# A change to a kernel

A Trainium2 kernel in raw Bass. Each change is traced through the code before it is run; then its result is given, and at the end why.

## The inputs

From the reference program:

~~~python
D_MODEL = 1024
BATCH = 1
SEQ = 256
DEPTH = 2
MEM_LEN = 256
HEAD_DIM = 64
EPS = 1e-6
A_WIDTH = D_MODEL // 2
A_HEADS = A_WIDTH // HEAD_DIM
MOBA_BLOCK = 256
MOBA_TOPK = 3
MOBA_QCHUNK = 64
B_HEADS = 4
B_VW = D_MODEL // 4
B_DV = B_VW // B_HEADS
B_DK = B_DV // 2
B_KW = B_HEADS * B_DK
GATE_RANK = 16
GATE_TEMP = 16.0
GLA_CHUNK = 64
M_WIDTH = D_MODEL // 4
M_HEADS = 4
M_DH = M_WIDTH // M_HEADS
IN_SPLITS = (A_WIDTH, A_WIDTH, A_WIDTH, A_WIDTH,
             B_KW, B_KW, B_VW, B_VW, GATE_RANK,
             M_WIDTH, M_WIDTH)
IN_PROJ = sum(IN_SPLITS)
CHUNK = 64
N_MIXERS = 2
D_FF = 256 * ((8 * D_MODEL // 3 + 255) // 256)
RMS_EPS = 1e-6
L2_EPS = 1e-6
SC_WIDTH = 3
GDN_HEAD_DIM = 128
GDN_K_HEADS = D_MODEL // 128
GDN_V_HEADS = 2 * GDN_K_HEADS
GDN_KEY_DIM = GDN_K_HEADS * GDN_HEAD_DIM
GDN_VAL_DIM = GDN_V_HEADS * GDN_HEAD_DIM
GDN_CONV_WIDTH = 4
GDN_CONV_DIM = 2 * GDN_KEY_DIM + GDN_VAL_DIM
GDN_IN_DIM = GDN_CONV_DIM + GDN_VAL_DIM + 2 * GDN_V_HEADS
def setup_inputs(seed=0):
    out = dict(first_inputs(seed))
    for name, value in second_inputs(seed + 1).items():
        if name != "x":
            out[name + "_2"] = value
    return out
def setup_inputs(seed=0):
    import zlib
    import numpy as np
    out = dict(_drawn_inputs(seed))
    spreads = {}
    factors = {'g_q_moba': 8.0,
     'g_k_moba': 8.0,
     'b_gate_up': 2.892,
     'g_gla_out': 5.729,
     'g_mem': 8.0,
     'g_q_mem': 8.0,
     'g_k_mem': 8.0,
     'gdn_dt_bias_2': 64.0,
     'gdn_norm_w_2': 35.909,
     'gdn_a_log_2': 8.0}
    for name, (base, spread) in spreads.items():
        noise = np.random.default_rng([zlib.crc32(name.encode()), seed]).standard_normal(out[name].shape)
        drawn = base * np.exp(spread * noise) if base else spread * noise
        out[name] = __import__('jax').numpy.asarray(drawn.astype(out[name].dtype))
    for name, factor in factors.items():
        out[name] = (out[name] * factor).astype(out[name].dtype)
    return out
~~~

## The kernel

This version passes the check below. Parts that the changes do not touch are left out, as marked.

~~~python
import math
import numpy as np
import concourse.bass as bass
from concourse import mybir
from contextlib import ExitStack
F32 = mybir.dt.float32
F32R = mybir.dt.float32r
BF16 = mybir.dt.bfloat16
U8 = mybir.dt.uint8
ACT = mybir.ActivationFunctionType
ALU = mybir.AluOpType
AX = mybir.AxisListType
P = 128
T = 256
TT = T // P
D = 1024
KT = D // P
EPS = 1e-6
RING = 4
SLOT = 2048
LEAD = 2
class Chain:
    def __init__(self, eng, sem):
        self.eng, self.sem, self.n = eng, sem, 0
    def mark(self, ins):
        self.n += 1
        ins.then_inc(self.sem, 1)
    def sync(self):
        self.eng.wait_ge(self.sem, self.n)
    def __call__(self, ins):
        self.mark(ins)
        self.sync()
class Signal:
    def __init__(self, sem, base):
        self.sem, self.base = sem, base
    def __call__(self, n):
        return self.sem, self.base + n
class Net:
# ... lines 39 to 91 left out
    def x_in(self, n):
        return self.x_halves[n - 1], 16
    def columns(self, ap, width=P, side=0):
        n, row = ap.shape[0], self.next_row[side]
        for at in range(0, P, width):
            self.row_loads[side == 2].append((self.rows[row:row + n, side, at:at + width], ap))
        self.next_row[side] += n
        assert self.next_row[side] <= P
        return self.cols[:, side, row:row + n]
    def vectors(self, name, l, width=P, side=0):
        if name not in self.booked:
            m = self.dram[name]
            self.booked[name] = self.columns(m.rearrange("l (k p) -> (l k) p", p=width), width, side)
        n = self.booked[name].shape[1] // self.dram[name].shape[0]
        return self.booked[name][:, l * n:(l + 1) * n]
    def sb(self, name, shape, dt=F32):
        t = self.ctx.enter_context(self.nc.sbuf_tensor(self.prefix + name, shape, dt))
        size = {BF16: 2, U8: 1}.get(dt, 4) * math.prod(shape[1:])
        if size % 64:
            self.ctx.enter_context(self.nc.sbuf_tensor(self.prefix + name + "_end", [P, 64 - size % 64], U8))
        return t
    def scratch_dram(self, name, shape):
        return self.nc.dram_tensor(name, shape, F32, kind="Internal").ap()
    def ps(self, name):
        return self.ctx.enter_context(self.nc.psum_tensor(name, [P, 512], F32))
    def shared_sem(self, name, total=0):
        if name not in self.shared:
            self.shared[name] = [self.sem(name), 0]
        sem, base = self.shared[name]
        self.shared[name][1] += total
        return Signal(sem, base)
    def sem(self, name):
        return self.ctx.enter_context(self.nc.semaphore(name))
class Walk:
    def __init__(self, net, eng, chain_sem=None):
        self.net, self.eng, self.u = net, eng, 0
        self.chain = Chain(eng, chain_sem) if chain_sem is not None else None
# ... lines 129 to 144 left out
    def split_hi(self, half=None, half_done=None):
        net, v, act = self.net, self.u, self.eng
        self.u += half != 0
        if v >= len(net.sizes):
            return
        n = net.sizes[v]
        part = slice(n // 2 if half == 1 else 0, n // 2 if half == 0 else n)
        act.wait_ge(net.raw_full[v % RING], 32 * (v // RING + 1))
        if v >= RING:
            act.wait_ge(net.unit_used, v - RING + 1)
        ins = act.activation(net.w_hi[:, v % RING, part], net.raw[:, v % RING, part], ACT.Copy)
        if half != 0:
            ins.then_inc(net.w_hi_ready, 1)
        elif half_done is not None:
            ins.then_inc(half_done, 1)
    def split_lo(self, half=None, half_ready=None, half_done=None):
        net, v, dve = self.net, self.u, self.eng
        self.u += half != 0
        if v >= len(net.sizes):
            return
        n = net.sizes[v]
        part = slice(n // 2 if half == 1 else 0, n // 2 if half == 0 else n)
        if half_ready is None:
            dve.wait_ge(net.w_hi_ready, v + 1)
        else:
            dve.wait_ge(*half_ready)
        ins = dve.tensor_tensor(net.w_lo[:, v % RING, part], net.raw[:, v % RING, part],
                                net.w_hi[:, v % RING, part].bitcast(F32), ALU.subtract)
        if half != 0:
            ins.then_inc(net.w_lo_ready, 1)
        elif half_done is not None:
            ins.then_inc(half_done, 1)
# ... lines 177 to 220 left out
    def first_units(self, pre, banks):
        net, pe = self.net, self.eng
        for tt in range(TT):
            for h in range(2):
                pe.wait_ge(*pre.lo(pre.groups.index((tt, h)) + 1))
                for q in range(2):
                    if pre.joined and (tt, h, q) == (0, 1, 1):
                        pre.turn(pe, 2)
                        pre.turn(pe, 3)
                    self.unit(net.x_hi, net.x_lo, 4 * h, 4, 512, banks, h == 0, h == 1, quarter=2 * tt + q,
                              ahead=h if tt == 0 else 0)
# ... lines 232 to 241 left out
                    mm = self.piece(u + n, x_hi, x_lo, k0, 2, 512, 2, tt, c, range(2), net.A[2 * tt + c][:, :],
                                    False, n == len(parts) - 1)
                    if n == len(parts) - 1 and (tt, c) != (1, 1):
                        mm.then_inc(post.bank_done.sem, 1)
                    if n == len(parts) - 1 and (tt, c) == (1, 0) and post.then is not None:
                        post.then.turn(pe, 0)
                        post.then.turn(pe, 1)
                if tt == 1:
                    mm.then_inc(net.unit_used, 1)
        self.u += len(parts)
class Pre:
    def __init__(self, net, name, g, before, x=None, x_hi=None, x_lo=None, root=True, direct=False):
        self.net, self.g = net, g
        self.x_ready, self.x_step, self.x_by = before
        self.joined = self.x_by == "tokens"
        if self.joined:
            self.groups = [(0, 0), (0, 1), (1, 0), (1, 1)]
        else:
            self.groups = [(0, 0), (1, 0), (0, 1), (1, 1)]
        self.turned = net.shared_sem("pre_turned", 4 if root else 0)
        self.gained = net.shared_sem("pre_gained", 4 if root and not direct else 0)
        self.hi = net.shared_sem("pre_x_hi", 0 if direct else 4 if root else KT)
        self.lo = net.shared_sem("pre_x_lo", 4 if root else KT)
        self.r_ready = net.shared_sem("pre_r", int(root))
        self.x = net.x if x is None else x
        self.x_hi = net.x_hi if x_hi is None else x_hi
        self.x_lo = net.x_lo if x_lo is None else x_lo
        self.banks = [net.G[0], net.G[1], net.M[0], net.M[1]]
    def part(self, m, n):
        tt, h = self.groups[n]
        return m[:, 4 * h:4 * h + 4, tt * P:(tt + 1) * P]
    def turn(self, pe, n):
        tt, h = self.groups[n]
        if self.joined:
            pe.wait_ge(*self.x_ready(n + 1))
        elif self.x_step:
            pe.wait_ge(*self.x_ready(self.x_step * (n // 2 + 1)))
        for k in range(4):
            mm = pe.transpose(self.banks[n][:, k * P:(k + 1) * P],
                              self.x[:, tt, (4 * h + k) * P:(4 * h + k + 1) * P], self.net.ident[:, :])
        mm.then_inc(self.turned.sem, 1)
    def pe(self, pe):
        for n in range(4):
            self.turn(pe, n)
    def columns(self, n):
        tt, h = self.groups[n]
        for k in range(4):
            at = 4 * h + k
            yield k, at, slice(tt * P, (tt + 1) * P), self.banks[n][:, k * P:(k + 1) * P], self.g[:, at:at + 1]
    def round_bank(self, act, n):
        act.wait_ge(*self.turned(n + 1))
        for k, at, tok, bank, g in self.columns(n):
            ins = act.activation(self.x_hi[:, at, tok], bank, ACT.Copy, scale=g)
        ins.then_inc(self.net.mem_rounded, 1)
    def rest_bank(self, dve, n):
        dve.wait_ge(self.net.mem_rounded, n + 1)
        for k, at, tok, bank, g in self.columns(n):
            ins = dve.scalar_tensor_tensor(out=self.x_lo[:, at, tok], in0=bank, scalar=g,
                                           in1=self.x_hi[:, at, tok].bitcast(F32), op0=ALU.mult, op1=ALU.subtract)
        ins.then_inc(self.lo.sem, 1)
    def kept_round(self, act, k, turned):
        act.activation(self.x_hi[:, k, :], turned[:, k, :], ACT.Copy, scale=self.g[:, k:k + 1]).then_inc(self.hi.sem, 1)
    def kept_rest(self, dve, k, turned):
        dve.wait_ge(*self.hi(k + 1))
        dve.scalar_tensor_tensor(out=self.x_lo[:, k, :], in0=turned[:, k, :], scalar=self.g[:, k:k + 1],
                                 in1=self.x_hi[:, k, :].bitcast(F32), op0=ALU.mult, op1=ALU.subtract)\
           .then_inc(self.lo.sem, 1)
    def round(self, w, n):
        w.eng.wait_ge(*self.gained(n + 1))
        w.eng.activation(self.part(self.x_hi, n), self.y(n), ACT.Copy).then_inc(self.hi.sem, 1)
    def act(self, w):
        for n in range(4):
            self.round(w, n)
    def y(self, n):
        return self.net.tmp[:, n % 2, :].rearrange("p (k t) -> p k t", k=4)
    def gain(self, dve, n):
        tt, h = self.groups[n]
        dve.wait_ge(*self.turned(n + 1))
        if n >= 2:
            dve.wait_ge(*self.lo(n - 1))
        dve.tensor_tensor(self.y(n), self.banks[n][:, :].rearrange("p (k t) -> p k t", k=4),
                          self.g[:, 4 * h:4 * h + 4].unsqueeze(2).to_broadcast([P, 4, P]), ALU.mult)           .then_inc(self.gained.sem, 1)
    def rest(self, dve, n):
        dve.wait_ge(*self.hi(n + 1))
        dve.tensor_tensor(self.part(self.x_lo, n), self.y(n), self.part(self.x_hi, n).bitcast(F32),
                          ALU.subtract).then_inc(self.lo.sem, 1)
    def dve(self, w):
        dve = w.eng
        for n in range(4):
            self.gain(dve, n)
            if n:
                self.rest(dve, n - 1)
        self.rest(dve, 3)
        dve.wait_ge(*self.lo(4))
    def act_r(self, w, r=None):
        act, net = w.eng, self.net
        for tt in range(TT):
            w.chain(act.activation(net.scratch[:, :], self.x[:, tt, :], ACT.Square,
                                   accum_out=net.ss[:, tt:tt + 1]))
        w.chain(act.activation(net.ss[:, :], net.ss[:, :], ACT.Ln, scale=1.0 / D, bias=EPS))
        if r is not None:
            act.activation(r[:, :], net.ss[:, :], ACT.Exp, scale=-0.5).then_inc(self.r_ready.sem, 1)
            act.wait_ge(*self.r_ready(1))
            return
        act.activation(net.r[:, :], net.ss[:, :], ACT.Exp, scale=-0.5).then_inc(self.r_ready.sem, 1)
class Post:
    def __init__(self, net, name, g_row, scale, brow_free):
        self.net, self.g_row, self.scale, self.brow_free = net, g_row, scale, brow_free
        self.then = None
        self.loaded = net.shared_sem("post_brow", 16)
        self.squared = net.shared_sem("post_squared", 4)
        self.half_split = net.shared_sem("post_half_split", 1)
        self.bank_done = net.shared_sem("post_bank", 3)
        self.r_ready = net.shared_sem("post_r", 2)
        self.scaled = net.shared_sem("post_scaled", 4)
        self.x_ready = net.shared_sem("post_x", 4)
    def pool(self, pool):
        if self.brow_free is not None:
            pool.wait_ge(*self.brow_free(4))
        pool.dma_start(self.net.brow[:, :], self.g_row.partition_broadcast(P)).then_inc(self.loaded.sem, 16)
    def squares(self, w, tt, c):
        act, net = w.eng, self.net
        if (tt, c) == (1, 1):
            act.wait_ge(net.unit_used, self.end)
        else:
            act.wait_ge(*self.bank_done(2 * tt + c + 1))
        act.activation(net.scratch[:, c * 512:(c + 1) * 512], net.A[2 * tt + c][:, :],
                       ACT.Square, accum_out=net.ss4[:, tt, c:c + 1]).then_inc(self.squared.sem, 1)
    def root(self, w, tt):
        act, net = w.eng, self.net
        act.wait_ge(*self.squared(2 * tt + 2))
        ss = net.post_ss[:, tt:tt + 1]
        w.chain(act.activation(ss, net.ss4[:, tt, 1:2], ACT.Copy, scale=1.0 / D, bias=EPS))
        w.chain(act.activation(ss, net.ss4[:, tt, 0:1], ACT.Ln, scale=1.0 / D, bias=ss))
        act.activation(net.post_r[:, tt:tt + 1], ss, ACT.Exp, scale=-0.5).then_inc(self.r_ready.sem, 1)
    def act(self, w):
        then = self.then
        w.split_hi()
        self.squares(w, 0, 0)
        w.split_hi(0, self.half_split.sem)
        self.squares(w, 0, 1)
        self.root(w, 0)
        w.split_hi(1)
        if then is not None:
            then.round(w, 0)
        self.squares(w, 1, 0)
        if then is not None:
            then.round(w, 1)
        self.squares(w, 1, 1)
        self.root(w, 1)
        if then is not None:
            then.round(w, 2)
            then.round(w, 3)
    def weigh(self, dve, tt, c):
        net, bank = self.net, self.net.A[2 * tt + c][:, :]
        dve.wait_ge(*self.squared(2 * tt + c + 1))
        dve.scalar_tensor_tensor(out=bank, in0=bank, scalar=self.scale, in1=net.brow[:, c * 512:(c + 1) * 512],
                                 op0=ALU.mult, op1=ALU.mult).then_inc(self.scaled.sem, 1)
    def add(self, dve, tt):
        net = self.net
        dve.wait_ge(*self.r_ready(tt + 1))
        dve.wait_ge(*self.scaled(2 * tt + 2))
        for c in range(2):
            cols = net.x[:, tt, c * 512:(c + 1) * 512]
            dve.scalar_tensor_tensor(out=cols, in0=net.A[2 * tt + c][:, :], scalar=net.post_r[:, tt:tt + 1],
                                     in1=cols, op0=ALU.mult, op1=ALU.add).then_inc(self.x_ready.sem, 1)
    def dve(self, w):
        dve, then = w.eng, self.then
        w.split_lo()
        w.split_lo(0, self.half_split(1))
        dve.wait_ge(*self.loaded(16))
        self.weigh(dve, 0, 0)
        self.weigh(dve, 0, 1)
        self.add(dve, 0)
        if then is not None:
            then.gain(dve, 0)
            then.gain(dve, 1)
            then.rest(dve, 0)
            then.rest(dve, 1)
        w.split_lo(1)
        self.weigh(dve, 1, 0)
        self.weigh(dve, 1, 1)
        self.add(dve, 1)
        if then is not None:
            then.gain(dve, 2)
            then.gain(dve, 3)
            then.rest(dve, 2)
            then.rest(dve, 3)
            dve.wait_ge(*then.lo(4))
        dve.wait_ge(*self.x_ready(4))
class Ffn:
    def __init__(self, net, name, w_gu, w_dn, pre_g, post_row, before, brow_free):
        self.net, self.w_gu, self.w_dn = net, w_gu, w_dn
        self.steps = w_dn.shape[0] // 256
        self.pre = Pre(net, name, pre_g, before)
        self.post = Post(net, name, post_row, 0.5, brow_free)
        self.x_ready = self.post.x_ready
        self.clamped = net.shared_sem("ffn_gate", self.steps)
        self.gated = net.shared_sem("ffn_sigmoid", self.steps)
        self.hidden = net.shared_sem("ffn_hidden", self.steps)
        self.by_blocks = range(1, self.steps - 2)
        self.h_turned = net.shared_sem("ffn_h_turned", self.steps - len(self.by_blocks))
        self.h_blocks = net.shared_sem("ffn_h_blocks", len(self.by_blocks))
        self.h_moved = net.shared_sem("ffn_h_moved", len(self.by_blocks))
        self.h_hi = net.shared_sem("ffn_h_hi", self.steps)
        self.h_lo = net.shared_sem("ffn_h_lo", self.steps)
        last = self.steps - 1
        order = [("g", 0, 0), ("g", 0, 1), ("g", 1, 0), ("g", 1, 1)]
        for j in range(2, last + 1):
            order += [("g", j, 0), ("g", j, 1), ("d", j - 2)]
        order += [("d", last - 1), ("d", last)]
        self.order, u0 = order, len(net.sizes)
        self.unit_end = {unit: u0 + n + 1 for n, unit in enumerate(order)}
        net.sizes += [4 * 512] * len(order)
        self.post.end = u0 + len(order)
    def tensors(self, net):
        self.z = net.sb("ffn_z", [P, TT, 256])
        self.e = net.sb("ffn_e", [P, TT, 256])
        self.gs = net.sb("ffn_gs", [P, TT, 256])
        self.h = net.sb("ffn_h", [P, TT, 256])
        self.hb = net.sb("ffn_hb", [P, TT, 2, 4, 32])
        self.hT = net.sb("ffn_hT", [P, 2, TT, 4, 32])
        self.hT_hi = net.sb("ffn_hT_hi", [P, 4, T], F32R)
        self.hT_lo = net.sb("ffn_hT_lo", [P, 4, T], F32R)
    def pool(self, pool):
        self.post.pool(pool)
    def sp(self, w):
        for unit in self.order:
            j = unit[1]
            if unit[0] == "g":
                kh = unit[2]
                src = self.w_gu[kh * 512:(kh + 1) * 512, :].rearrange("(k p) (g n) -> p k g n", p=P, g=2)
                w.load([4, 2, 256], src[:, :, :, j * 256:(j + 1) * 256])
            else:
                w.load([2, D], self.w_dn[j * 256:(j + 1) * 256, :].rearrange("(k p) n -> p k n", p=P))
    def banks(self, j):
        if j == 0:
            return self.net.A[0:2]
        return self.net.G if j % 2 else self.net.M
    def turn_bank(self, j):
        return self.net.M[0] if j == 0 else self.banks(j)[0]
    def turns(self, j):
        return j + 1 if j == 0 else j + 1 - len(self.by_blocks)
    def gate_up(self, w, j, kh):
        net = self.net
        if kh == 0 and j >= 2:
            w.eng.wait_ge(*(self.hidden(j - 1) if j - 2 in self.by_blocks else self.h_lo(j - 1)))
        b0, b1 = self.banks(j)
        w.unit(net.x_hi, net.x_lo, 4 * kh, 4, 512, [[b0], [b1]], kh == 0, kh == 1)
    def turn(self, w, j):
        net, pe = self.net, w.eng
        if j in self.by_blocks:
            return
        pe.wait_ge(*self.hidden(j + 1))
        bank = self.turn_bank(j)
        for kk in range(2):
            for tt in range(TT):
                mm = pe.transpose(bank[:, kk * T + tt * P:kk * T + (tt + 1) * P],
                                  self.h[:, tt, kk * P:(kk + 1) * P], net.ident[:, :])
        mm.then_inc(self.h_turned.sem, 1)
    def down(self, w, j):
        net = self.net
        w.eng.wait_ge(*self.h_lo(j + 1))
        w.unit(self.hT_hi, self.hT_lo, 2 * (j % 2), 2, 512, [net.A[0:2], net.A[2:4]], j == 0, False, pieces=2)
    def pe(self, w):
        net, pe = self.net, w.eng
        if self.pre.joined:
            w.first_units(self.pre, [[net.A[0]], [net.A[1]]])
            pe.wait_ge(*self.pre.gained(4))
        else:
            for h in range(2):
                for q in range(4):
                    if q % 2 == 0:
                        pe.wait_ge(*self.pre.lo(self.pre.groups.index((q // 2, h)) + 1))
                    if (h, q) == (0, 3):
                        self.pre.turn(pe, 2)
                        self.pre.turn(pe, 3)
                    w.unit(net.x_hi, net.x_lo, 4 * h, 4, 512, [[net.A[0]], [net.A[1]]], h == 0, h == 1, quarter=q)
        self.gate_up(w, 1, 0)
        self.turn(w, 0)
        self.gate_up(w, 1, 1)
        last = self.steps - 1
        for j in range(2, last):
            self.gate_up(w, j, 0)
            self.gate_up(w, j, 1)
            self.down(w, j - 2)
        self.gate_up(w, last, 0)
        self.gate_up(w, last, 1)
        self.turn(w, last - 1)
        self.down(w, last - 2)
        self.turn(w, last)
        w.last_units(self.post, [(self.hT_hi, self.hT_lo, 2 * (j % 2), self.h_lo(j + 1)) for j in (last - 1, last)])
    def sigmoid(self, w, j):
        act = w.eng
        act.wait_ge(*self.clamped(j + 1))
        w.chain(act.activation(self.e[:, :, :], self.z[:, :, :], ACT.Exp, scale=-1.0))
        w.chain(act.activation(self.e[:, :, :], self.e[:, :, :], ACT.Ln, bias=1.0))
        act.activation(self.e[:, :, :], self.e[:, :, :], ACT.Exp, scale=-1.0).then_inc(self.gated.sem, 1)
    def move(self, w, j, half):
        act = w.eng
        if j not in self.by_blocks:
            return
        if half == 0:
            act.wait_ge(*self.h_blocks(j))
            if j > 1:
                act.wait_ge(*self.h_lo(j))
        for i in (2 * half, 2 * half + 1):
            for b in range(4):
                ins = act.activation(self.hT[32 * b:32 * b + 32, :, :, i, :].rearrange("p k t n -> p t k n"),
                                     self.hb[32 * i:32 * i + 32, :, :, b, :], ACT.Copy)
                if half == 0 or (i, b) != (3, 3):
                    w.chain.mark(ins)
                else:
                    ins.then_inc(self.h_moved.sem, 1)
    def hid_hi(self, w, j):
        act = w.eng
        at = 2 * (j % 2)
        if j in self.by_blocks:
            w.chain.sync()
            act.wait_ge(*self.h_moved(j))
            if j >= 2:
                act.wait_ge(self.net.unit_used, self.unit_end["d", j - 2])
            src = self.hT[:, :, :, :, :].rearrange("p k t i n -> p (k t i n)")
        else:
            act.wait_ge(*self.h_turned(self.turns(j)))
            src = self.turn_bank(j)[:, :]
        act.activation(self.hT_hi[:, at:at + 2, :].rearrange("p k t -> p (k t)"), src, ACT.Copy).then_inc(self.h_hi.sem, 1)
    def act(self, w):
        act = w.eng
        if not self.pre.joined:
            self.pre.round(w, 2)
            self.pre.round(w, 3)
        w.split_hi()
        self.pre.act_r(w)
        w.split_hi()
        act.wait_ge(*self.pre.r_ready(1))
        self.sigmoid(w, 0)
        for j in range(1, self.steps):
            w.split_hi()
            if j == 1:
                self.hid_hi(w, 0)
            self.move(w, j - 1, 0)
            if j < self.steps - 1:
                w.split_hi()
            self.move(w, j - 1, 1)
            if j > 1:
                self.hid_hi(w, j - 1)
            self.sigmoid(w, j)
            w.split_hi()
        self.hid_hi(w, self.steps - 1)
        self.post.act(w)
    def clamp(self, w, j):
        net, dve = self.net, w.eng
        dve.wait_ge(net.unit_used, self.unit_end["g", j, 1])
        for tt in range(TT):
            ins = dve.tensor_scalar(self.z[:, tt, :], self.banks(j)[tt][:, 0:256], net.r[:, tt:tt + 1], CLAMP,
                                    ALU.mult, ALU.max)
        ins.then_inc(self.clamped.sem, 1)
    def gate(self, w, j):
        net, dve = self.net, w.eng
        dve.wait_ge(*self.gated(j + 1))
        w.chain(dve.tensor_tensor(self.gs[:, :, :], self.z[:, :, :], self.e[:, :, :], ALU.mult))
        for tt in range(TT):
            ins = dve.scalar_tensor_tensor(out=self.h[:, tt, :], in0=self.banks(j)[tt][:, 256:512],
                                           scalar=net.r[:, tt:tt + 1], in1=self.gs[:, tt, :],
                                           op0=ALU.mult, op1=ALU.mult)
        ins.then_inc(self.hidden.sem, 1)
        if j in self.by_blocks:
            dve.wait_ge(*self.hidden(j + 1))
            if j > 1:
                dve.wait_ge(*self.h_moved(j - 1))
            dve.transpose(self.hb[:, :, :, :, :].rearrange("p t k b n -> p (t k b n)"),
                          self.h[:, :, :].rearrange("p t c -> p (t c)")).then_inc(self.h_blocks.sem, 1)
    def hid_lo(self, w, j):
        dve = w.eng
        dve.wait_ge(*self.h_hi(j + 1))
        at = 2 * (j % 2)
        src = self.hT[:, :, :, :, :].rearrange("p k t i n -> p (k t i n)") if j in self.by_blocks \
            else self.turn_bank(j)[:, :]
        dve.tensor_tensor(self.hT_lo[:, at:at + 2, :].rearrange("p k t -> p (k t)"), src,
                          self.hT_hi[:, at:at + 2, :].rearrange("p k t -> p (k t)").bitcast(F32),
                          ALU.subtract).then_inc(self.h_lo.sem, 1)
    def dve(self, w):
        dve = w.eng
        if not self.pre.joined:
            self.pre.gain(dve, 2)
            self.pre.gain(dve, 3)
            self.pre.rest(dve, 2)
            self.pre.rest(dve, 3)
            dve.wait_ge(*self.pre.lo(4))
        w.split_lo()
        dve.wait_ge(*self.pre.r_ready(1))
        self.clamp(w, 0)
        w.split_lo()
        self.gate(w, 0)
        for j in range(1, self.steps):
            w.split_lo()
            if j == 1:
                self.hid_lo(w, 0)
            self.clamp(w, j)
            if j < self.steps - 1:
                w.split_lo()
            if j > 1:
                self.hid_lo(w, j - 1)
            self.gate(w, j)
            w.split_lo()
        self.hid_lo(w, self.steps - 1)
        self.post.dve(w)
HD = 64
HEADS_A, HEADS_M, HEADS_B = 8, 4, 4
DK_B = 32
RANK = 16
LEVELS = [64, 32, 16, 8, 4, 2, 1]
CLAMP = -43.0
CHUNKS = {"b": (2048, 512), "gr": (2560, 272), "m": (2832, 512), "qa": (0, 512), "ka": (512, 512),
          "va": (1024, 512), "ga": (1536, 512)}
FIRST_ORDER = """
    mempre
    unit:mem:0:0 keep:1 keep:0
    unit:mem:0:1 keep:2 rms:mem hi:2:0 lo:2:0 hi:2:1
    unit:mem:0:2
    unit:mem:0:3
    unit:mem:1:0 lo:2:1
    unit:mem:1:1 keep:3 hi:3:0 xpre hi:3:1 lo:3:0 evac:mem
    unit:mem:1:2 hi:4:0 hi:4:1
    unit:mem:1:3 lo:3:1 rms:x
    unit:gr:0:0
    unit:gr:0:1
    unit:gr:0:2 evac:gr hi:5:0 lo:4:0
    unit:gr:0:3 lo:4:1
    unit:gr:1:0
    unit:gr:1:1
    unit:gr:1:2
    unit:gr:1:3
    unit:b:0:0 norm1:mk hi:5:1 turn:rb lo:5:0 lo:5:1 hi:6:0
    unit:b:0:1
    unit:b:0:2 lo:6:0 hi:6:1 lo:6:1
    unit:b:0:3 z decay
    unit:b:1:0
    unit:b:1:1
    unit:b:1:2
    unit:b:1:3 hi:7:0 norm2:mk
    unit:m:0:0
    unit:m:0:1
    unit:m:0:2 hi:7:1 evac:b kexp turn:qkb
    unit:m:0:3 hi:8:0 hi:8:1
    unit:m:1:0 lo:7:0
    unit:m:1:1 hi:9:0 hi:9:1
    unit:m:1:2 evac:m lo:7:1 spread lo:8:0 hi:10:0
    unit:m:1:3 lo:8:1 hi:10:1 lo:9:0 levels:0:0
    unit:qa:0:0
    unit:qa:0:1 norm1:qm hi:11:0 lo:9:1 evac:qa
    unit:qa:0:2 levels:0:1
    unit:qa:0:3
    unit:qa:1:0 hi:11:1 hi:12:0
    unit:qa:1:1 levels:0:2 lo:10:0 hi:12:1
    unit:qa:1:2
    unit:qa:1:3 lo:10:1 norm1:qa lo:11:0 glav:0 glav:1 levels:1:0
    unit:ka:0:0
    unit:ka:0:1 norm2:qm turn:mk
    unit:ka:0:2 hi:13:0 lo:11:1
    unit:ka:0:3 hi:13:1 levels:1:1 hi:14:0
    unit:ka:1:0 gate1:b lo:12:0
    unit:ka:1:1
    unit:ka:1:2 levels:1:2 hi:14:1
    unit:ka:1:3 glav:2 glav:3 lo:12:1 turn:qm norm2:qa
    unit:va:0:0 gcopy lo:13:0 evac:ka norm1:gla
    unit:va:0:1 scores:8 turn:qa0
    unit:va:0:2 lo:13:1
    unit:va:0:3 pturn:8 scores:10 hi:15:0 hi:15:1 turn:qa1 pv:8
    unit:va:1:0 pturn:9
    unit:va:1:1 lo:14:0
    unit:va:1:2
    unit:va:1:3 norm1:ka pv:9 lo:14:1 hi:16:0 gate2:b norm2:gla hi:16:1 pturn:10 norm2:ka pturn:11
    unit:ga:0:0 evac:va pv:10 turn:ka0 lo:15:0 hi:17:0
    unit:ga:0:1 gfin lo:15:1 scores:0 gate1:m
    unit:ga:0:2 hi:17:1
    unit:ga:0:3 turn:ka1 pv:11 lo:16:0 pturn:0 join:1 scores:2 gate2:m jgate:1
    unit:ga:1:0
    unit:ga:1:1 pv:0 pturn:1
    unit:ga:1:2 cturn:2 cturn:3
    unit:ga:1:3 lo:16:1 lo:17:0 evac:ga pv:1 pturn:2 hi:18:0 pturn:3 scores:4
    out:0:1:0
    out:0:1:1 pv:2 pturn:4 gate1:a gate_ln gate_exp lo:17:1 pv:3 scores:6 join:2 gate2:a pturn:5
    out:0:1:2 jgate:2 hi:18:1
    out:0:1:3 lo:18:0
    out:1:1:0
    out:1:1:1 pv:4 hi:19:0 pturn:6 lo:18:1 cturn:0 pv:5 pturn:7 join:3 hi:19:1 jgate:3 hi:20:0 pv:6 lo:19:0 lo:19:1
        pv:7
    out:0:0:0
    out:0:0:2 cturn:1
    out:1:1:2
    out:1:1:3 next:hi:0 hi:20:1 next:lo:0 next:hi:1 next:hi:2 next:lo:1 next:hi:3 next:hi:4 next:hi:5 next:hi:6
        add:0 next:lo:2 lo:20:0 next:lo:3 next:lo:4 lo:20:1 hi:21:0
    out:0:0:1
    out:0:0:3 hi:21:1 lo:21:0
    out:1:0:0 lo:21:1
    out:1:0:1
    out:1:0:2 next:lo:5 next:lo:6 next:hi:7
    out:1:0:3 next:lo:7 add:1
""".split()
SECOND_ORDER = """
    hi:2:0 lo:2:0
    unit:mem:0:0 hi:2:1 hi:3:0 lo:2:1
    unit:mem:0:1
    unit:mem:0:2 hi:3:1
    unit:mem:0:3
    unit:mem:1:0 xpre
    unit:mem:1:1
    unit:mem:1:2 evac:mem hi:4:0 lo:3:0
    unit:mem:1:3
    unit:gr:0:0
    unit:gr:0:1 lo:3:1 lo:4:0 hi:4:1 rms:mem lo:4:1 rms:x
    unit:gr:0:2
    unit:gr:0:3 evac:gr hi:5:0 hi:5:1
    unit:gr:1:0 norm1:mk
    unit:gr:1:1
    unit:gr:1:2
    unit:gr:1:3
    unit:b:0:0 turn:rb
    unit:b:0:1 z lo:5:0 lo:5:1 hi:6:0
    unit:b:0:2
    unit:b:0:3 mempre lo:6:0
    unit:b:1:0 hi:6:1
    unit:b:1:1 lo:6:1 decay norm2:mk hi:7:0 hi:7:1
    unit:b:1:2 evac:b
    unit:b:1:3 kexp
    unit:m:0:0
    unit:m:0:1 lo:7:0 turn:qkb
    unit:m:0:2 hi:8:0 hi:8:1 hi:9:0 lo:7:1
    unit:m:0:3
    unit:m:1:0 hi:9:1
    unit:m:1:1 spread evac:m lo:8:0
    unit:m:1:2
    unit:m:1:3 lo:8:1 gate1:b levels:0:0 lo:9:0 lo:9:1
    unit:qa:0:0
    unit:qa:0:1
    unit:qa:0:2 hi:10:0 levels:0:1 lo:10:0 lo:10:1 hi:10:1
    unit:qa:0:3
    unit:qa:1:0
    unit:qa:1:1 lo:11:0 hi:11:0
    unit:qa:1:2 levels:0:2
    unit:qa:1:3
    unit:ka:0:0 hi:11:1 evac:qa norm1:qm hi:12:0 glav:0 gate1:m hi:12:1 norm2:qm norm1:qa glav:1 levels:1:0 turn:mk
    unit:ka:0:1
    unit:ka:0:2
    unit:ka:0:3 lo:11:1 norm2:qa levels:1:1 hi:13:0 lo:12:0 turn:qm
    unit:ka:1:0 hi:13:1 hi:14:0 turn:qa0 lo:12:1
    unit:ka:1:1 levels:1:2
    unit:ka:1:2
    unit:ka:1:3 lo:13:0 glav:2 glav:3 lo:13:1 evac:ka scores:8
    unit:va:0:0 gate2:b
    unit:va:0:1
    unit:va:0:2
    unit:va:0:3 hi:14:1 gcopy hi:15:0 norm1:gla pturn:8
    unit:va:1:0 norm2:gla lo:14:0 scores:10 pturn:9 hi:15:1 lo:14:1 hi:16:0
    unit:va:1:1
    unit:va:1:2 norm1:ka
    unit:va:1:3 hi:16:1 norm2:ka lo:15:0 pv:8 pturn:10 lo:15:1
    unit:ga:0:0 evac:va gfin pv:9 turn:ka0 lo:16:0 turn:qa1 pv:10 pturn:11 hi:17:0 scores:0 turn:ka1
    unit:ga:0:1
    unit:ga:0:2 gate2:m
    unit:ga:0:3 lo:16:1 join:1 pturn:0 pv:11 hi:17:1 scores:2 pturn:1
    unit:ga:1:0 jgate:1
    unit:ga:1:1 lo:17:0 cturn:2 evac:ga
    unit:ga:1:2
    unit:ga:1:3 pv:0 cturn:3 pturn:2 pv:1 hi:18:0 gate1:a gate_ln gate_exp lo:17:1 scores:4 pturn:3 hi:18:1
    out:0:1:0
    out:0:1:1
    out:0:1:2 pv:2 hi:19:0 pturn:4 hi:19:1 gate2:a scores:6
    out:0:1:3 pv:3 pturn:5 join:2
    out:1:1:0
    out:1:1:1 jgate:2 pv:4 lo:18:0 lo:18:1 pturn:6 cturn:0 pv:5 lo:19:0 pturn:7 pv:6 hi:20:0 join:3 pv:7 jgate:3
    out:0:0:0
    out:0:0:2 cturn:1
    out:1:1:2
    out:1:1:3 lo:19:1 lo:20:0
    out:0:0:1
    out:0:0:3 hi:20:1 fpre:h:0 add:0
    out:1:0:0 lo:20:1 hi:21:0
    out:1:0:1 fpre:g:0 hi:21:1 fpre:l:0 fpre:h:1 fpre:t:0 fpre:g:1 lo:21:0 fpre:l:1 fpre:t:1 add:1
    out:1:0:2 lo:21:1
    out:1:0:3
""".split()
class Block:
    def __init__(self, net, name, l, dram, gain, before):
        self.net, self.l, self.x_before, self.name = net, l, (before[0] if l else None), name
        self.w_in, self.w_mem, self.w_out = dram["w_in"][l], dram["w_mem_kv"][l], dram["w_out"][l]
        self.mem_dram = dram["mem"][0].rearrange("(t p) d -> p t d", p=P)
        self.w_gate_up = dram["w_gate_up"][l]
        self.g_gla_row = dram["g_gla_out"][l:l + 1, :]
        self.prev = self.next = self.follow = None
        self.mem_g = net.vectors("g_mem", l, side=2)
        self.x_g = net.vectors("g_pre", l, side=2)
        self.before = before
        self.head_g = {y: net.vectors(f"g_{k}", l, HD)
                       for y, k in (("qa", "q_moba"), ("ka", "k_moba"), ("qm", "q_mem"), ("mk", "k_mem"))}
        self.b_gate = net.vectors("b_gate_up", l)
        self.steps = [tuple(x.split(":")) for x in (SECOND_ORDER if l else FIRST_ORDER)]
        self.norms = [x[1] for x in self.steps if x[0] == "norm1"]
        self.evacs = [x[1] for x in self.steps if x[0] == "evac"]
        self.gates = [x[1] for x in self.steps if x[0] == "gate1"]
        self.items = [int(x[1]) + one for x in self.steps if x[0] == "scores" for one in range(2)]
        self.misc = [x for x in self.steps if x[0] in ("turn", "z", "pturn", "cturn")]
# ... lines 846 to 921 left out
    def pair(self, step):
        if step[0] == "levels":
            return [("level", 2 * int(step[1]) + one, step[2]) for one in range(2)]
        if step[0] == "scores":
            return [("score", int(step[1]) + one) for one in range(2)]
        return []
    def misc_no(self, step):
        return self.misc.index(step)
    def g_no(self, use):
        return self.g_uses.index(use)
    def item_no(self, n):
        return self.items.index(n)
    def pool(self, pool):
        net = self.net
        if self.x_before is not None:
            pool.wait_ge(*self.prev.cat_part(4))
        pool.dma_start(self.w_gate[:, :], self.w_gate_up).then_inc(self.small_loaded.sem, 16)
        pool.dma_start(self.g_gla[:, :], self.g_gla_row.partition_broadcast(P)).then_inc(self.small_loaded.sem, 16)
    def sp(self, w):
        def cols(m, rows, at, width):
            return m[rows[0]:rows[1], at:at + width].rearrange("(k p) n -> p k n", p=P)
# ... lines 943 to 960 left out
    def pe(self, w):
        net, pe = self.net, w.eng
        ident = net.ident
        def take_misc(step):
            n = self.misc_no(step)
            if n >= 2 and self.misc[n - 2][0] == "cturn":
                pe.wait_ge(*self.cat_lo(self.cturns.index(self.misc[n - 2]) + 1))
            elif n >= 2:
                pe.wait_ge(*self.misc_free(n - 1))
            return net.M[n % 2]
        def take_g(use):
            n = self.g_no(use)
            if n >= 2:
                before = self.g_uses[n - 2]
                if before[0] == "level":
                    pe.wait_ge(*self.levels_in(self.level_no(before)))
                elif before[1] >= HEADS_A:
                    pe.wait_ge(*self.probs(self.item_no(before[1]) + 1))
                else:
                    pe.wait_ge(*self.maxed(self.item_no(before[1]) + 1))
            return net.G[n % 2]
        for step in self.steps:
# ... lines 983 to 1080 left out
            elif kind == "glav":
# ... lines 1082 to 1086 left out
                O = net.A[3]
# ... lines 1088 to 1120 left out
            elif kind == "pv":
# ... lines 1122 to 1128 left out
                O = net.A[3]
# ... lines 1130 to 1165 left out
    def level_no(self, use):
        return [u for u in self.g_uses if u[0] == "level"].index(use) + 1
# ... lines 1168 to 1299 left out
    def unit_end(self, c):
        n = self.u0
        for step in self.steps:
            if step[0] == "unit" and step[3] == "3":
                n += 1
                if step[1:3] == (c, "1"):
                    return n
# ... lines 1307 to 1501 left out
class Conv:
# ... lines 1503 to 1520 left out
        steps = "unit:c:0:0 unit:c:0:1 c:0 unit:v:0:0 unit:v:0:1 cv:0 unit:b:0:0 turncv:0 unit:b:0:1 b:0 " \
                "unit:c:1:0 turnb:0 mul:0 unit:c:1:1 c:1 unit:v:1:0 unit:v:1:1 cv:1 unit:b:1:0 turncv:1 " \
                "unit:b:1:1 b:1 turnb:1 mul:1 out"
        self.steps = [tuple(x.split(":")) for x in steps.split()]
        self.chunks = [("c", 0), ("v", 0), ("b", 0), ("c", 1), ("v", 1), ("b", 1)]
    def tensors(self, net):
        self.c = net.sb("sc_c", [P, TT, 512])
        self.b = net.sb("sc_b", [P, TT, 512])
        self.cvs = net.sb("sc_cv", [P, TT, 512])
        self.t = net.sb("sc_t", [P, 4, T])
        self.y_hi = net.sb("sc_y_hi", [P, KT, T], F32R)
        self.y_lo = net.sb("sc_y_lo", [P, KT, T], F32R)
    def pool(self, pool):
        self.post.pool(pool)
    def sp(self, w):
        for what, half in self.chunks:
            at = {"b": 0, "c": D, "v": 2 * D}[what] + 512 * half
            for h in range(2):
                w.load([4, 512], self.w_in[512 * h:512 * h + 512, at:at + 512].rearrange("(k p) n -> p k n", p=P))
        for h in range(4):
            w.load([2, D], self.w_out[256 * h:256 * h + 256, :].rearrange("(k p) n -> p k n", p=P))
    def banks(self, n):
        A = self.net.A
        return (A[0], A[1]) if n % 2 == 0 else (A[2], A[3])
# ... lines 1545 to 1685 left out
GH, GV = 8, 16
NQ = 4
GDN_ORDER = """
# ... lines 1689 to 1810 left out
T_COL = (0, 32, 0, 0)
class Gdn:
# ... lines 1813 to 1858 left out
        self.steps = [tuple(x.split(":")) for x in GDN_ORDER]
# ... lines 1860 to 1867 left out
    def half_of(self, step):
        if step[0] in ("qk", "ot"):
            return int(step[1]) % 2
        return 1 if step[0] == "ba" else int(step[2])
    def u_of(self, c):
        return self.u[:, [x for x in self.evacs if x != "ba"].index(c) % 2]
# ... lines 1874 to 1886 left out
        self.before = net.sb("gd_before", [P, P])
# ... lines 1888 to 1955 left out
    def C(self, engine, g):
        sem, per = {"pe": (self.c_pe, 11), "act": (self.c_act, 10), "dve": (self.c_dve, 6)}[engine]
        return lambda n: sem[g % 2](per * (g // 2) + n)
    def kk_done(self, eng, g):
        eng.wait_ge(*self.bank_dve[0](self.reads(("kk", str(g), "0"))))
# ... lines 1961 to 2007 left out
    def load(self, w, n):
        if n == 2:
            w.load([KT, 32], self.w_in[:, 6 * D:6 * D + 32].rearrange("(k p) n -> p k n", p=P))
        elif n < 25:
            c = self.chunks[0 if n < 2 else (n + 1) // 2]
            at = {"q": 0, "k": D, "v": 2 * D, "z": 4 * D}[c[0]] + 512 * int(c[1])
            h = n if n < 2 else (n + 1) % 2
            w.load([4, 512], self.w_in[512 * h:512 * h + 512, at:at + 512].rearrange("(k p) n -> p k n", p=P))
        else:
            h = n - 25
            w.load([2, D], self.w_out[256 * h:256 * h + 256, :].rearrange("(k p) n -> p k n", p=P))
    def released_by(self, step):
        if step[0] == "kk" and step[2] == "1":
            return "k_min"
        return step[0] if step[0] == "ot" else "dve" if step[0] in ("conv", "qk", "kk") else "act"
    def take(self, eng, step):
        b = self.half_of(step)
        before = self.uses[b][:self.uses[b].index(step)]
# ... lines 2026 to 2035 left out
    def written(self, eng, step):
        b = self.half_of(step)
        eng.wait_ge(*self.bank_pe[b](self.uses[b].index(step) + 1))
        return self.net.A[2 + b]
    def reads(self, step):
        b = self.half_of(step)
        by = self.released_by(step)
        return [self.released_by(x) for x in self.uses[b][:self.uses[b].index(step) + 1]].count(by)
# ... lines 2044 to 2254 left out
    def act(self, w):
# ... lines 2256 to 2258 left out
        for step in self.steps:
# ... lines 2260 to 2347 left out
            elif kind == "kd":
                g, j = int(step[1]), int(step[2])
                n = self.kks.index(step[1:3])
                E = self.QK[g][:, 2 * j:2 * j + 2, :]
# ... lines 2352 to 2386 left out
    def ctile(self, c):
        return {"q": 0, "k": GH, "v": 2 * GH}[c[0]] + 4 * int(c[1])
    def core_act(self, w, g, x):
# ... lines 2390 to 2396 left out
        U, X = self.U[g], self.X[i]
# ... lines 2398 to 2669 left out
        phases, before, brow_free = [], (net.x_in, 1, "columns"), None
        def gain(ap):
            return net.columns(ap.rearrange("(k p) -> k p", p=P))
# ... lines 2673 to 2706 left out
        def _(sp):
            w = Walk(net, sp)
            for ph in phases:
                ph.sp(w)
            for n in range(4):
                sp.wait_ge(*before[0](n + 1))
                part = (slice(None), n // 2, slice(n % 2 * 512, n % 2 * 512 + 512))
                sp.dma_start(out_t[part], net.x[part]).then_inc(net.out_done, 16)
            sp.wait_ge(net.out_done, 64)
# ... lines 2716 to 2762 left out
        def _(act):
            w = Walk(net, act, net.act_chain)
            act.preload_act_table_set("natural_log_exp_and_others")
            act.wait_ge(net.rows_clear, 1)
            for dst, src in net.row_loads[1]:
                act.dma_start(dst, src).then_inc(net.first_params, 16)
            act.wait_ge(net.rows_turned, 1)
            act.activation(net.cols[:, 2, :], net.M[1][:, 0:P], ACT.Copy).then_inc(net.cols_ready, 1)
            act.wait_ge(net.cols_ready, 1)
            for ph in phases:
                ph.act(w)
        @block.vector
        def _(dve):
            w = Walk(net, dve, net.dve_chain)
            dve.memset(net.rows[:, :, :], 0.0).then_inc(net.rows_clear, 1)
            dve.wait_ge(net.cols_ready, 1)
            for ph in phases:
                ph.dve(w)
        @block.tensor
        def _(pe):
            w = Walk(net, pe)
            pe.wait_ge(net.consts, 2)
            pe.wait_ge(net.rows_clear, 1)
            pe.wait_ge(net.first_params, 16 * len(net.row_loads[1]))
            pe.transpose(net.M[1][:, 0:P], net.rows[:, 2, :], net.ident[:, :]).then_inc(net.rows_turned, 1)
            for ph in phases:
                ph.pe(w)
INPUTS = ["x", "mem", "g_pre", "w_in", "g_q_moba", "g_k_moba", "w_gate_up", "b_gate_up", "g_gla_out",
# ... lines 2791 to 2793 left out
def kernel(**inputs):
    import concourse.bacc as bacc
    from concourse.bass_utils import run_bass_kernel_spmd
    nc = bacc.Bacc("TRN2", target_bir_lowering=False, num_devices=1)
    arrays, dram = {}, {}
    for name in INPUTS:
        arrays[f"in_{name}"] = np.ascontiguousarray(inputs[name])
        dram[name] = nc.dram_tensor(f"in_{name}", arrays[f"in_{name}"].shape, F32, kind="ExternalInput").ap()
    out = nc.dram_tensor("out", (1, T, D), F32, kind="ExternalOutput").ap()
    program(nc, dram, out)
    return run_bass_kernel_spmd(nc, [arrays], core_ids=[0]).results[0]["out"]
~~~

## The check

Each version is built for the chip and then run in the instruction-level simulator with its race detector on. The run must end, and the outputs must be finite and agree with the reference within bounds. A version can fail by a data race, a semaphore race, a deadlock, NaN or inf, wrong values, a read of memory that it has not written, or a refusal by the build. The simulator fills memory that was never written with NaN and refuses most reads of bytes that still belong to an earlier tile. The race detector takes semaphore waits and drains, with what follows from them, as order. Queue order serves between TensorE's matmuls and transposes, except in the row-tile case below; on another engine it does not order a compute instruction's write after an earlier compute instruction's read, whatever the distance. It also counts as data races, when nothing orders them, two engines on one PSUM bank and 32-partition quadrant, reads included; two matmuls from different row tiles of one tiling mode into one bank and quadrant; and two Pool instructions in which different Q7 cores both read or both write the same 16 partitions, the cores being counted from each operand's start partition. A wait on an engine's compute instruction covers its earlier compute instructions. Most reads of SBUF or PSUM bytes last written under another tensor's name are refused, padding included.

## Change 1, to the kernel above

~~~diff
--- before.py
+++ after.py
@@ -439,7 +439,7 @@
         self.clamped = net.shared_sem("ffn_gate", self.steps)
         self.gated = net.shared_sem("ffn_sigmoid", self.steps)
         self.hidden = net.shared_sem("ffn_hidden", self.steps)
-        self.by_blocks = range(1, self.steps - 2)
+        self.by_blocks = range(0, self.steps - 2)
         self.h_turned = net.shared_sem("ffn_h_turned", self.steps - len(self.by_blocks))
         self.h_blocks = net.shared_sem("ffn_h_blocks", len(self.by_blocks))
         self.h_moved = net.shared_sem("ffn_h_moved", len(self.by_blocks))
@@ -481,7 +481,7 @@
     def turn_bank(self, j):
         return self.net.M[0] if j == 0 else self.banks(j)[0]
     def turns(self, j):
-        return j + 1 if j == 0 else j + 1 - len(self.by_blocks)
+        return j + 1 - len(self.by_blocks)
     def gate_up(self, w, j, kh):
         net = self.net
         if kh == 0 and j >= 2:
@@ -542,8 +542,8 @@
         if j not in self.by_blocks:
             return
         if half == 0:
-            act.wait_ge(*self.h_blocks(j))
-            if j > 1:
+            act.wait_ge(*self.h_blocks(j + 1))
+            if j > 0:
                 act.wait_ge(*self.h_lo(j))
         for i in (2 * half, 2 * half + 1):
             for b in range(4):
@@ -558,7 +558,7 @@
         at = 2 * (j % 2)
         if j in self.by_blocks:
             w.chain.sync()
-            act.wait_ge(*self.h_moved(j))
+            act.wait_ge(*self.h_moved(j + 1))
             if j >= 2:
                 act.wait_ge(self.net.unit_used, self.unit_end["d", j - 2])
             src = self.hT[:, :, :, :, :].rearrange("p k t i n -> p (k t i n)")
@@ -608,8 +608,8 @@
         ins.then_inc(self.hidden.sem, 1)
         if j in self.by_blocks:
             dve.wait_ge(*self.hidden(j + 1))
-            if j > 1:
-                dve.wait_ge(*self.h_moved(j - 1))
+            if j > 0:
+                dve.wait_ge(*self.h_moved(j))
             dve.transpose(self.hb[:, :, :, :, :].rearrange("p t k b n -> p (t k b n)"),
                           self.h[:, :, :].rearrange("p t c -> p (t c)")).then_inc(self.h_blocks.sem, 1)
     def hid_lo(self, w, j):
~~~

### Trace

1. The hunks, in order.
 - Hunk 1: `by_blocks` becomes `range(0, self.steps - 2)`. This resizes `ffn_h_turned`, `ffn_h_blocks` and `ffn_h_moved`.
 - Hunk 2: `turns(j)` loses its case for j == 0. It indexes `h_turned`.
 - Hunk 3: in `move`, the `h_blocks` wait becomes `j + 1`, and the `h_lo(j)` wait applies from j = 1. It touches `hb` and `hT`.
 - Hunk 4: in `hid_hi`, the wait becomes `h_moved(j + 1)`.
 - Hunk 5: in `gate`, the wait before the DVE transpose becomes `h_moved(j)` for j > 0.
 - No hunk touches `Ffn.act`, `Ffn.dve` or `Ffn.pe`, though what they call for j = 0 changes route.

2. Sizes. D_FF = 256 * ((2730 + 255) // 256) = 256 * 11 = 2816, so `steps` is 11. Before, `by_blocks` was 1..8 (8 items) and `h_turned` had total 3. After, it is 0..8 (9 items) and `h_turned` has total 2. Increments of `h_turned` come from `turn`, which returns early for j in `by_blocks`. `turn(w, 0)` now does nothing, while `turn(w, 9)` and `turn(w, 10)` give two increments. `turns(9)` = 10 - 9 = 1 and `turns(10)` = 2. Totals and indices agree, so a second instance's base is also right.

3. Counts of `h_blocks` and `h_moved`. `gate` increments `h_blocks` once per j in 0..8, so step j's transpose gives count j + 1. `move` waits `self.h_blocks(j + 1)`, which matches. `move` increments `h_moved` only at half 1, (i, b) == (3, 3), once per j, giving count j + 1 after step j. `hid_hi` waits `self.h_moved(j + 1)`, which matches the producer's number. `gate(j)` waits `h_moved(j)`, meaning step j - 1 has been moved out of `hb`, which is the right reuse condition. For j = 1 that is count 1, for j = 8 count 8. The numbers are consistent as numbers; whether each producer comes ahead of its waiter depends on issue order.

4. Issue order on ACT: where does `move(w, 0, ...)` stand relative to `hid_hi(w, 0)`? The loop of `Ffn.act`, which is printed in full, reads, up to `self.sigmoid(w, j)`:
 - `w.split_hi()`
 - `if j == 1: self.hid_hi(w, 0)`
 - `self.move(w, j - 1, 0)`
 - `if j < self.steps - 1: w.split_hi()`
 - `self.move(w, j - 1, 1)`
 - `if j > 1: self.hid_hi(w, j - 1)`

 For j = 2, ACT runs move(1, 0), move(1, 1), then hid_hi(1), so the producer is ahead. For j = 9 it runs move(8, 0), move(8, 1), hid_hi(8), also ahead. For j = 10, move(9) returns and hid_hi(9) takes the turned bank. For j = 1 the order is hid_hi(0), move(0, 0), move(0, 1), so the consumer is ahead of its producer.

5. Follow j = 1 by hand. `hid_hi(w, 0)`: 0 is now in `by_blocks`, so the first branch runs. `w.chain.sync()` waits for marks already issued and passes, the last being those of `sigmoid(w, 0)`. Then `act.wait_ge(*self.h_moved(1))` needs `ffn_h_moved` at base + 1. For the first Ffn the base is 0 if no earlier instance has reserved part of it; for a later one the base equals the total of earlier increments, so the wait still needs one increment of this instance. The only line that increments this semaphore is `ins.then_inc(self.h_moved.sem, 1)` in `move`, on ACT itself, and for this instance the first such instruction is in `move(w, 0, 1)`, issued after the wait. ACT's stream cannot pass its own wait. Before the change, j = 0 took the other branch and waited `h_turned(1)`, which PE raised in `turn(w, 0)`; that instruction is now gone too.

6. Could another engine release ACT? DVE at j = 1 runs `split_lo`, then `hid_lo(w, 0)`, which waits `self.h_hi(1)`. That is raised by the ACTIVATE after ACT's stuck wait, so DVE stops there as well. PE finishes unit g(1, 1) if its weights are split. It then goes to g(2, 0), whose `hidden(1)` wait is met by DVE's gate(0), and stops for want of split weights or at `down(w, 0)`, which waits `h_lo(1)`. No engine writes `ffn_h_moved`. The wait is permanent on every schedule.

7. Is there a race or refusal met first? The added DVE transpose for j = 0 reads `h` after `dve.wait_ge(*self.hidden(1))`, which covers both writes of `h`. Its output `hb` has 2 * 2 * 4 * 32 = 512 fp32 per partition, against 2 * 256 = 512 in `h`, the same instruction shape as for j = 1..8. No earlier block of this instance uses `hb`; an earlier instance's last readers of `hb` finish ahead of its `h_moved` increments, which its own `hid_hi`, `h_hi`, `hid_lo` chain passes to DVE. In PSUM, `banks(0)` is A[0:2]. The removed `turn` frees M[0] of one write and two reads, so nothing is added there. `gate_up(2)` writes M[0] and M[1] once `hidden(1)` holds, and nothing now reads M[0] for j = 0. No tensor grows, so space is unchanged.

8. Would `gate(w, 1)` overwrite `h` while the j = 0 transpose reads it? DVE queue order does not cover this, but the `w.chain(...)` on `self.gs` in `gate(w, 1)` waits on a later DVE compute instruction, and a wait on an engine's compute instruction covers its earlier compute instructions. That closes it. DVE does not even reach that line, since it stops in `hid_lo(w, 0)`.

9. Weighing. The renumbering of `turns`, `h_blocks` and `h_moved` is consistent, and steps 2, 3, 7 and 8 show no fault of their own. The one fault is in the unchanged special case `if j == 1: self.hid_hi(w, 0)`, placed ahead of `move(w, 0, 0)` and `move(w, 0, 1)`: ACT waits for an increment that only its own later instruction gives. It is certain on every schedule and falls in the first Ffn, well ahead of any output. The left-out lines of `Walk` and `program` cannot reorder a printed ACT stream. The forecast is a hang with ACT at `h_moved`, DVE at `h_hi` and PE starved behind them.

Verdict before the run: it deadlocks (chance of passing: 2 in 100).

### Result

The version deadlocked.

~~~text
DeadlockException: Deadlock detected!
simulate(): machine quiescent with 56 timeline(s) still parked — deadlock:
  core 0 I-1770: parked on SemWait { wait: SyncWait { sync_type: semaphore, id: 163, ant_name: Some("ffn_h_moved"), wait_mode: sem_ge_imm, wait_value: Some(1), wait_reg: None }, receive_overhead_ns: 8 }
  core 0 I-200: parked on SemWait { wait: SyncWait { sync_type: semaphore, id: 106, ant_name: Some("unit_used"), wait_mode: sem_ge_imm, wait_value: Some(46), wait_reg: None }, receive_overhead_ns: 0 }
  core 0 I-5176: parked on SemWait { wait: SyncWait { sync_type: semaphore, id: 164, ant_name: Some("ffn_h_hi"), wait_mode: sem_ge_imm, wait_value: Some(1), wait_reg: None }, receive_overhead_ns: 7 }
[cut]
~~~

## Trying a fix

Steps 4 and 5 found it: I-1770, parked on `ffn_h_moved` at 1, is ACT in `hid_hi(w, 0)`, ahead of `move(w, 0, 1)`. I-5176, on `ffn_h_hi` at 1, is DVE in `hid_lo(w, 0)`. The list is cut; `unit_used` at 46 is likely a starved refill.

~~~diff
--- before.py
+++ after.py
@@ -579,12 +579,9 @@
         for j in range(1, self.steps):
             w.split_hi()
-            if j == 1:
-                self.hid_hi(w, 0)
             self.move(w, j - 1, 0)
             if j < self.steps - 1:
                 w.split_hi()
             self.move(w, j - 1, 1)
-            if j > 1:
-                self.hid_hi(w, j - 1)
+            self.hid_hi(w, j - 1)
             self.sigmoid(w, j)
             w.split_hi()
~~~

ACT now issues both halves of `move(w, 0, ...)` before `hid_hi(w, 0)`, so `h_moved(1)` has its producer ahead. DVE's early `hid_lo(w, 0)` now also waits behind ACT's second `split_hi`, which needs only an already finished unit of this Ffn. `h_lo(1)` guards `hT` before `move(w, 1, 0)`. No count or size changes. The remaining risk is a hidden reuse hazard, since `hb` and `hT` are written one step earlier and left-out placement may matter. Chance of passing: 90 in 100.

The patched version passed the check.

The run confirms that the deadlock is gone and no hidden fault fails the check; the patched version was not run on a chip. The patch cures the fault, but `clamp(w, 1)` now stands behind more ACT work. Moving both `move` calls ahead of the early call should serve too. The forecast's "needs only an already finished unit" is false: `split_hi` also waits `net.raw_full`. The refill is a guess at left-out lines.

## Why change 1 failed

The rule comes from the code and the message: a wait placed before its sole producer on one in-order stream never ends. Before the change, the early call was safe because another engine, PE, raised `h_turned` for it. The Trainium skill's page on debugging hangs names unsatisfiable semaphore waits as a cause, so a chip would hang too (not run).

The trace in hindsight. The forecast was right, and by the real cause: steps 4 and 5 decided it. Step 7 is false in "one write": the removed `turn` for j = 0 made four transposes into M[0] (two `kk` times two `tt`); the two reads are right. Step 6 is false in "No engine writes `ffn_h_moved`": ACT's own `move` does, behind the stuck wait, as step 5 says. The message settles step 5's base: the waited value is 1, so the base is 0. Where PE stops, left open in step 6, the shown lines do not name. The patched version's pass bears out the renumbering in steps 2 and 3.

To carry over. When a range that selects a code path is widened to a new index, look for calls special-cased for that index, and check that a wait on the new path whose only producer runs on the same engine comes after that producer, and that waits across engines close no cycle.
